# A change to a kernel

A Trainium2 kernel in raw Bass. Each change is traced through the code before it is run; then its result is given, and at the end why.

## The inputs

From the reference program:

~~~python
D_MODEL = 1024
BATCH = 1
SEQ = 256
DEPTH = 1
GRID_W = 64
CTX_LEN = 256
N_MIXERS = 4
N_MOD = 6
EPS = 1e-6
FFN_HIDDEN = -(-8 * D_MODEL // (3 * 256)) * 256
GLA_HEADS = 4
GLA_QK = D_MODEL // 2
GLA_VD = D_MODEL
GLA_DK = GLA_QK // GLA_HEADS
GLA_DV = GLA_VD // GLA_HEADS
GLA_RANK = 16
GLA_GATE_NORM = 16.0
GLA_CHUNK = 64
GLA_IN = 2 * GLA_QK + GLA_VD + D_MODEL + 2 * GLA_RANK
HY_SHORT = 3
HY_BANDS = 16
HY_EMB = 1 + 2 * HY_BANDS
HY_FILTER_DIM = 64
HY_DECAY_TARGET = 1e-2
HY_FAST_DECAY = 0.3
HY_SLOW_DECAY = 1.5
ML_HEADS = 4
ML_INNER = 2 * D_MODEL
ML_DH = ML_INNER // ML_HEADS
ML_BLOCK = 4
ML_NBLOCKS = ML_INNER // ML_BLOCK
ML_CONV = 3
ML_CHUNK = 64
S5_GROUP = 16
S5_GROUPS = D_MODEL // S5_GROUP
S5_STATE = 64
S5_DT_MIN = 1e-3
S5_DT_MAX = 1e-1
N_GLA = (DEPTH + 3) // N_MIXERS
N_HY = (DEPTH + 2) // N_MIXERS
N_ML = (DEPTH + 1) // N_MIXERS
N_S5 = DEPTH // N_MIXERS
DEPTH_2 = 2
HEAD_DIM = 64
ROPE_THETA = 10000.0
RMS_EPS = 1e-6
QBLK = 128
NEG_INF = -1e30
def setup_inputs(seed=0):
    out = dict(first_inputs(seed))
    for name, value in second_inputs(seed + 1).items():
        if name != "x":
            out[name + "_2"] = value
    return out
def setup_inputs(seed=0):
    import zlib
    import numpy as np
    out = dict(_drawn_inputs(seed))
    spreads = {}
    factors = {'gla_norm_g': 5.087, 'ev_q_norm_2': 7.09, 'ev_kv_norm_2': 3.753}
    for name, (base, spread) in spreads.items():
        noise = np.random.default_rng([zlib.crc32(name.encode()), seed]).standard_normal(out[name].shape)
        drawn = base * np.exp(spread * noise) if base else spread * noise
        out[name] = jnp.asarray(drawn.astype(out[name].dtype))
    for name, factor in factors.items():
        out[name] = (out[name] * factor).astype(out[name].dtype)
    return out
~~~

## The kernel

This version passes the check below. Parts that the changes do not touch are left out, as marked.

~~~python
from contextlib import ExitStack
import numpy as np
import concourse.bass as bass
from concourse import mybir
ACT = mybir.ActivationFunctionType
ALU = mybir.AluOpType
F32 = mybir.dt.float32
F32R = mybir.dt.float32r
BF16 = mybir.dt.bfloat16
U32 = mybir.dt.uint32
AX = mybir.AxisListType.X
P = 128
SEQ = 256
NT = SEQ // P
D = 1024
KD = D // P
EPS = 1e-6
GRID = 64
GH, GDK, GDV, RANK, CHUNK = 4, 128, 256, 16, 64
GLA_QK, GLA_V = GH * GDK, GH * GDV
# ... lines 21 to 25 left out
HD = 64
# ... lines 27 to 30 left out
MLP_RING = 4
# ... lines 32 to 35 left out
C_ID, C_GM, C_NM, C_MR, C_OM, C_OR, C_PM = 0, 128, 384, 896, 1024, 2048, 2304
C_ALL = 2816
VA_C, VA_CC, VA_NG, VA_MB, VA_QN, VA_KN, VA_BG, VA_N = 0, 8, 16, 48, 96, 98, 99, 107
VB_MIX, VB_MLP, VB_N = 0, 16, 32
SLOT = 2048
SLOTS = 5
# ... lines 42 to 48 stand in the diff
    c[:, C_ID:C_ID + P] = np.eye(P)
    j, i = np.meshgrid(np.arange(P), np.arange(P), indexing="ij")
# ... lines 51 to 72 left out
    for t in range(NT):
        rows = slice(t * P, t * P + P)
# ... lines 75 to 80 left out
def program(nc, a, out):
    with ExitStack() as ctx:
# ... lines 83 to 86 left out
        bank = [ctx.enter_context(nc.psum_tensor(f"bank{i}", [P, 512], F32)) for i in range(8)]
# ... lines 88 to 94 left out
        work = area("work", 21504)
        hTs = area("hT", 4096)
        res = sb("residual", [P, NT, D])
        xn = sb("normed", [P, NT, D])
# ... lines 99 to 102 left out
        eff = sb("eff", [P, 5, KD])
        silc = sb("silc", [P, KD, 32])
        wglr = sb("wglr", [P, KD, 2 * RANK])
        gnrow = sb("gnrow", [P, GDV])
        stat = sb("stat", [P, 192])
        zero = sb("zero", [P, 512], BF16)
# ... lines 109 to 113 left out
        ident = consts[:, C_ID:C_ID + P]
        eps = stat[:, 90:91]
        def view(t, at, *dims):
            n = 1
            for d in dims:
                n *= d
            v = t[:, at:at + n]
            if len(dims) == 2:
                return v.rearrange("p (a b) -> p a b", b=dims[1])
            if len(dims) == 3:
                return v.rearrange("p (a b c) -> p a b c", b=dims[1], c=dims[2])
            if len(dims) == 4:
                return v.rearrange("p (a b c d) -> p a b c d", b=dims[1], c=dims[2], d=dims[3])
            return v
# ... lines 128 to 144 left out
        sT = view(work, 12288, 2, 2, 4, P)
        qT = view(work, 14336, GH, SEQ)
        vG = view(work, 15360, 4, GLA_V)
        rG = view(work, 19456, NT, D)
        keT = view(hTs, 0, 2, GH, 4, P)
        reset = work[:, 19200:21504]
        states = view(work, 4096, 2, 2, GH, GDV)
        og = view(work, 0, NT, D)
        oT = view(hTs, 2048, KD, SEQ)
# ... lines 154 to 162 stand in the diff
        act_s = view(work, 19456, 2, 512)
        hT2 = [view(over(f"hT_{w}", "hT", 2048 * i, 2048), 0, KD, SEQ) for i, w in enumerate(("high", "low"))]
        mid2 = [view(over(f"hidden_{w}", "work", 17408 + 1024 * i, 1024), 0, 2, 512) for i, w in enumerate(("high", "low"))]
        ffU = [[over(f"ffn_up{j}_{w}", "work", at + 2048 * i, 2048) for i, w in enumerate(("high", "low"))]
               for j, at in enumerate((10240, 0))]
        ffD = [[over(f"ffn_down{j}_{w}", "work", at + 4096 + 1024 * i, 1024) for i, w in enumerate(("high", "low"))]
# ... lines 169 to 194 left out
        odT = view(work, 12800, KD, SEQ)
# ... lines 196 to 198 left out
        omask = view(consts, C_OM, NT, 512)
        orope = view(consts, C_OR, NT, 2, HD)
# ... lines 201 to 210 stand in the diff
            c_ps c_std c_ready cT_ps cT_act cT_dve kpe_ready qk_ps qk_act qk_dve vn_ps vn_act vn_dve
            mk_ps mk_out mv_ps mv_out mq_ps mq_rot mqT_ps mqT_out bias_ready
# ... lines 213 to 219 left out
        def plan(key, at, parts, free, ring=None):
            e = Load()
            size = sum(int(np.prod(sh)) for _, sh, _ in parts)
            assert at + size <= POOL, key
            e.at, e.size, e.parts, e.free = at, size, parts, free
            name = ring or f"w_{key}"
            if name not in landed:
                landed[name] = [sem(name), 0]
            landed[name][1] += 16 * len(parts)
            e.sem, e.value = landed[name][0], landed[name][1]
            e.after = {}
            for b in loads:
                if b.at < at + size and at < b.at + b.size:
                    e.after[b.free[0]] = max(b.free[1], e.after.get(b.free[0], 0))
            loads.append(e)
            return e
        def pv(e, i=0):
            off, sh, _ = e.parts[i]
            return view(pool, e.at + off, *sh)
        mod_v = a["mod_w"][0].rearrange("(k p) (s c) -> p k s c", p=P, c=512)
# ... lines 240 to 251 left out
        L = {}
# ... lines 253 to 270 left out
        for c in range(len(GLA_CHUNKS)):
            ring_weights(c)
# ... lines 273 to 284 stand in the diff
        L["c"] = plan("ev_c", 12288, [(0, (KD, 416), evin[:, :, 1536:1952])], ("c_ps", 2), ring="w_ring0")
        for i in range(4):
            L["qk", i] = plan(f"ev_qk{i}", (15616, 0, 2048, 4096)[i], [(0, (KD, 256), evin[:, :, 256 * i:256 * i + 256])], ("qk_ps", 2 * i + 2), ring=f"w_ring{i + 1}")
        L["va"] = plan("ev_v", 6144, [(0, (KD, 512), evin[:, :, 1024:1536])], ("vn_ps", 2), ring="w_ffn0")
        L["ukv"] = plan("ev_ukv", 10240, [(0, (1, 1024), ukv)], ("mv_ps", 2), ring="w_ffn1")
        L["uq"] = plan("ev_uq", 11264, [(0, (2, 768), uq)], ("mq_ps", 4), ring="w_ffn2")
        for i in range(2):
            L["eo", i] = plan(f"ev_out{i}", [8192, 12288][i], [(0, (4, D), evo[:, 4 * i:4 * i + 4, :])], ("out_used", i + 3),
                              ring=f"w_ffn{i + 3}")
        def plan_mlp(l):
            L["mlp", l] = []
            for st in range(MLP_RING * MLP_LOOPS):
                L["mlp", l].append(plan(f"mlp{l}_{st}", 4096 * ((st + 2 * l) % MLP_RING),
                                        [(0, (KD, 256), w1v[l][:, :, st, :]), (2048, (2, D), w2v[l][:, st, :, :])],
                                        ("loD_ready", FFC + 16 * l + st + 1),
                                        ring=f"w_mlp{st % MLP_RING}"))
# ... lines 301 to 304 left out
        for i in range(2):
            L["oo", i] = plan(f"od_out{i}", [0, 4096][i], [(0, (4, D), odo[:, 4 * i:4 * i + 4, :])], ("out_used", i + 5),
                              ring=f"w_ring{i}")
# ... lines 308 to 336 left out
        def _(sp):
            def fetch(e):
                for name, value in e.after.items():
                    sp.wait_ge(s[name], value)
                for off, sh, src in e.parts:
                    sp.dma_start(view(pool, e.at + off, *sh), src).then_inc(e.sem, 16)
            def fetch_ring(bundles, ring, parts_of):
# ... lines 344 to 346 left out
                with sp.Fori(0, rounds - 1) as i:
                    for j in range(ring):
                        e = bundles[j]
                        sp.wait_ge(s[e.free[0]], i * ring + e.free[1])
                        for (off, sh, _), src in zip(e.parts, parts_of(i + 1, j)):
                            sp.dma_start(view(pool, e.at + off, *sh), src).then_inc(e.sem, 16)
                for e in bundles[rounds * ring:]:
                    fetch(e)
            sp.dma_start(consts[:, 0:P], a["consts"][:, 0:P]).then_inc(s["consts_loaded"], 16)
            sp.wait_ge(s["c_loaded"], 32)
            for key in early:
# ... lines 358 to 365 stand in the diff
                fetch(L[key])
            fetch_ring(L["mlp", 0], MLP_RING, lambda r, j: (w1v[0][:, :, r * MLP_RING + j, :], w2v[0][:, r * MLP_RING + j, :, :]))
            fetch_ring(L["od"], 3, lambda m, g: [odin[:, :, g, j, m, :] for j in range(3)])
            fetch(L["oo", 0])
            fetch(L["oo", 1])
            fetch_ring(L["mlp", 1], MLP_RING, lambda r, j: (w1v[1][:, :, r * MLP_RING + j, :], w2v[1][:, r * MLP_RING + j, :, :]))
            for t in range(NT):
                for h in range(2):
                    sp.wait_ge(s["out_ready"], 2 * t + h + 1)
                    sp.dma_start(out[0, t * P:t * P + P, 512 * h:512 * h + 512], xn[:, t, 512 * h:512 * h + 512]).then_inc(s["stored"], 16)
            sp.wait_ge(s["stored"], 16 * 2 * NT)
        @block.gpsimd
        def _(g):
            g.memset(silc[:, :, :], 0.0).then_inc(s["silc_zeroed"], 1)
            g.memset(wgate, 0.0).then_inc(s["pool_zeroed"], 1)
            g.memset(zero[:, :], 0.0).then_inc(s["zero_ready"], 1)
            g.wait_ge(s["pool_zeroed"], 1)
            for z in range(2):
                for copy in range(4):
                    lo = 2 * RANK * copy + RANK * z
# ... lines 386 to 388 left out
            g.dma_start(skew, a["ev_rpb_2"].rearrange("o h r c -> o (h r c)").to_broadcast([GRID, RPB])).then_inc(s["table_copied"], 16)
            g.wait_ge(s["gain_loaded"], 16)
            g.wait_ge(s["silu_r"], 4)
            for t in range(NT):
                for h in range(GH):
                    v = rG[:, t, GDV * h:GDV * h + GDV]
                    g.tensor_tensor(v, v, gnrow[:, :], ALU.mult).then_inc(s["gr_ready"], 1)
# ... lines 396 to 406 left out
            for h in range(NA_H):
                g.tensor_tensor(nabias[:, h], nabias[:, h], na_mask, ALU.add).then_inc(s["bias_ready"], 1)
# ... lines 409 to 411 left out
        def _(act):
# ... lines 413 to 419 left out
            for at, src in [(VB_MIX, a["norm_mix_2"]), (VB_MLP, a["norm_mlp_2"])]:
                act.dma_start(hTs[at:at + 16, 2 * P:3 * P], src.rearrange("o (r p) -> (o r) p", p=P)).then_inc(s["vecs_loaded"], 16)
# ... lines 422 to 429 left out
            def mod_copy(i):
                act.wait_ge(s["mod_rows"], i + 1)
                if i >= 2:
                    act.wait_ge(s["mod_turned"], i - 1)
                act.activation(slice_rows(i), slice_bank(i, 0)[:, :], ACT.Copy).then_inc(s["mod_copied"], 1)
            def norm_stats(n, src, ready, count, before=None):
                junk = work[:, 0:D] if n < 2 else work[:, 20480:20480 + D]
                for t in range(NT if before else 0):
                    before(t)
                for t in range(NT):
                    act.wait_ge(ready, count if n < 2 else count - 1 + t)
                    at = NS + 6 * n + t
                    chain(act.activation(junk, src[:, t, :], ACT.Square, accum_out=stat[:, at:at + 1]))
                    act.activation(stat[:, at + 2:at + 3], stat[:, at:at + 1], ACT.Sqrt, bias=eps, scale=1.0 / D).then_inc(s["std_ready"], 1)
            def norm_evac(n, dst, gain, shift, order=by_sma, split=False):
                for b in (0, 2):
                    act.wait_ge(s["xT_ps"], 4 * n + b + 1)
                    for k in (2 * b, 2 * b + 1):
                        src = turned_bank(n, b)[:, 256 * (k - 2 * b):256 * (k - 2 * b) + 256]
                        ins = act.activation(by_sma(dst(k)), order(src), ACT.Identity, scale=gain(k),
                                             bias=shift(k) if shift else 0.0)
                    ins.then_inc(s["hT_act"], 1)
                    if split:
                        for k in (2 * b, 2 * b + 1):
                            src = turned_bank(n, b)[:, 256 * (k - 2 * b):256 * (k - 2 * b) + 256]
                            ins = act.activation(by_sma(hT2[0][:, k, :]), order(src), ACT.Identity, scale=gain(k),
                                                 bias=shift(k) if shift else 0.0)
# ... lines 457 to 477 left out
            act.wait_ge(s["eff_ready"], 2)
            norm_evac(0, lambda k: hT_all[:, k, 0:256], lambda k: eff[:, 0, k:k + 1], lambda k: mods[:, k, 1:2])
            norm_evac(1, lambda k: hT_all[:, k, 256:512], lambda k: eff[:, 1, k:k + 1], lambda k: mods[:, k, 0:1])
            def gla_split_high(c):
                e = L[GLA_CHUNKS[c]]
                act.wait_ge(e.sem, e.value)
                if c >= 2:
                    act.wait_ge(s[GLA_USED[c - 2][0]], GLA_USED[c - 2][1])
                act.activation(gla_high[c % 2][:, :], pool[:, e.at:e.at + SLOT], ACT.Copy).then_inc(s["gla_hi"], 1)
            act.wait_ge(s["hT_act"], 4)
            act.wait_ge(s["hT_dve"], 4)
            for half in range(2):
                act.activation(gla_hT[0][:, 2048 * half:2048 * half + 2048], work[:, 15104 + 2048 * half:17152 + 2048 * half], ACT.Copy)\
                   .then_inc(s["gla_hT_hi"], 1)
# ... lines 492 to 503 left out
            for z in range(2):
                act.activation(G2[:, z], G2[:, z], ACT.Ln, bias=1.0).then_inc(s["gate_ln"], 1)
            gla_split_high(2)
            mod_copy(4)
            def gate_exponents(z):
# ... lines 509 to 511 left out
                act.activation(kd[:, z], G2[:, z, :, 256:512], ACT.Exp, scale=-1.0 / GATE_NORM).then_inc(s["exp_b"], 1)
                act.activation(decay[:, 32 * z:32 * z + 32], bend[:, 32 * z:32 * z + 32], ACT.Exp, scale=1.0 / GATE_NORM)\
                   .then_inc(s["decay_ready"], 1)
            def gate_to_end(z):
                act.wait_ge(s["d_ready"], 2 * z + 2)
                act.activation(G1[:, z], G1[:, z], ACT.Exp, scale=1.0 / GATE_NORM).then_inc(s["exp_d"], 1)
            gla_split_high(3)
            mod_copy(5)
            gate_exponents(0)
# ... lines 521 to 535 stand in the diff
                   .then_inc(s["silu_r"], 1)
            for zh in range(1, 8, 2):
                act.wait_ge(s["keT_ps"], zh + 1)
                act.activation(keT[:, zh // GH, zh % GH], bank[zh % 4][:, :].rearrange("p (t d) -> p t d", t=4), ACT.Copy)\
# ... lines 540 to 551 stand in the diff
                    for k in (2 * b, 2 * b + 1):
                        ins = act.activation(order(dst[:, k, :]), by_sma(bank[4 + b][:, 256 * (k - 2 * b):256 * (k - 2 * b) + 256]), ACT.Copy)
# ... lines 554 to 556 left out
            act.wait_ge(s["og_ready"], 2)
            high(ffU[0][0], ffn[0], 0, ffn[0].value, "hiU_ready")
            high(ffD[0][0], ffn[0], 2048, ffn[0].value, "hiD_ready")
            def y_stats(n, t):
                act.wait_ge(*((s["y_half"], n + 1) if t == 0 else y_done(n)))
                for b in (2 * t, 2 * t + 1):
                    chain(act.activation(xn[:, t, 512 * (b % 2):512 * (b % 2) + 512], bank[b][:, :], ACT.Square, accum_out=stat[:, 32 + b:33 + b]))
# ... lines 564 to 571 stand in the diff
            def ffn_step(f, j, n_up, n_down, landed_at):
                act.wait_ge(s["ff_ps"], f + 1)
# ... lines 574 to 599 left out
            act.activation(stat[:, 44:46], stat[:, 40:42], ACT.Sqrt, bias=eps, scale=1.0 / QR).then_inc(s["c_std"], 1)
            act.activation(stat[:, 46:48], stat[:, 42:44], ACT.Sqrt, bias=eps, scale=1.0 / KVR).then_inc(s["c_std"], 1)
# ... lines 602 to 607 left out
            for k in range(2):
                act.activation(cT[:, k, :], bank[4][:, 256 * k:256 * k + 256], ACT.Copy,
                               scale=vecA[:, VA_QN + k:VA_QN + k + 1]).then_inc(s["cT_act"], 1)
# ... lines 611 to 617 left out
            def exp_unit(u, j, halves, scale, col):
# ... lines 619 to 622 left out
                for h in range(halves):
                    src = score[:, j % 2, h * w:h * w + w] if scale == 1.0 else bank[3 + j % 2][:, h * w:h * w + w]
                    ins = act.activation(prob[:, j % 2, h * w:h * w + w], src, ACT.Exp, scale=scale,
                                         bias=stat[:, 48 + 2 * (j % 4) + h:49 + 2 * (j % 4) + h], accum_out=col(h))
# ... lines 627 to 742 left out
        def _(dve):
# ... lines 744 to 746 left out
            dve.tensor_copy(vecA[:, 0:VA_NG], bank[4][:, 0:VA_NG]).then_inc(s["vec_cols"], 1)
            def norm_scale(n, src, dst, before=None):
                at = NS + 6 * n
                for t in range(NT if before else 0):
                    before(t)
                for t in range(NT):
                    dve.wait_ge(s["std_ready"], STD_AT[n] + t + 1)
                    chain(dve.reciprocal(stat[:, at + 4 + t:at + 5 + t], stat[:, at + 2 + t:at + 3 + t]))
                    if n > 1 and t == 0:
                        dve.wait_ge(s["xT_ps"], 4 * n)
                    if n == 7:
                        for h in range(2):
                            half = slice(512 * h, 512 * h + 512)
                            dve.scalar_tensor_tensor(out=dst[:, t, half], in0=src[:, t, half], scalar=stat[:, at + 4 + t:at + 5 + t],
                                                     in1=frow[:, half], op0=ALU.mult, op1=ALU.mult).then_inc(s["out_ready"], 1)
                    else:
                        dve.tensor_scalar(dst[:, t, :], src[:, t, :], stat[:, at + 4 + t:at + 5 + t], None, ALU.mult)\
                           .then_inc(s["xn_ready"], 1)
# ... lines 765 to 787 left out
            def mod_reduce(i):
                dve.wait_ge(s["mod_turned"], i + 1)
                v = slice_bank(i, 1)[:, :].rearrange("p (c g q) -> p c q g", c=4, g=4)[:, :, 0:2, :]
                cols = mods[:, 4 * i:4 * i + 4, :]
                chain(dve.tensor_reduce(cols, v, AX, ALU.add))
                bias = vecA[:, VA_MB + 4 * i:VA_MB + 4 * i + 4].unsqueeze(2).to_broadcast([P, 4, 2])
                dve.tensor_tensor(cols, cols, bias, ALU.add).then_inc(s["mod_cols"], 1)
            def eff_scale(i, m, j, g):
                dve.scalar_tensor_tensor(out=eff[:, i, :], in0=mods[:, KD * m:KD * m + KD, j], scalar=1.0,
                                         in1=vecA[:, VA_NG + KD * g:VA_NG + KD * g + KD], op0=ALU.add, op1=ALU.mult)\
                   .then_inc(s["eff_ready"], 1)
            dve.wait_ge(s["vec_ps"], 2)
            dve.tensor_copy(vecA[:, VA_NG:VA_N], bank[6][:, 0:VA_N - VA_NG]).then_inc(s["vec_cols"], 1)
            dve.wait_ge(s["vec_ps"], 3)
            dve.tensor_copy(vecB[:, :], bank[7][:, 0:VB_N]).then_inc(s["vec_cols"], 1)
# ... lines 803 to 825 left out
            def proj(j):
# ... lines 827 to 832 left out
                else:
                    half, tile = (j - 8) // 4, (j - 8) % 4
# ... lines 835 to 859 left out
            def decayed(z):
                dve.wait_ge(s["exp_b"], 2 * z + 2)
                dve.wait_ge(s["proj_out"], 8)
# ... lines 863 to 892 left out
            decayed(0)
            decayed(1)
# ... lines 895 to 921 stand in the diff
                    dve.wait_ge(s["sT_ps"], 2 * z + u + 1)
                    mask = consts[:, C_GM + P * z:C_GM + P * z + P].bitcast(U32).unsqueeze(1).to_broadcast([P, 4, P])
                    dve.copy_predicated(sT[:, z, u], mask, bank[4 + 2 * z + u][:, :].rearrange("p (a i) -> p a i", a=4))\
                       .then_inc(s["sT_ready"], 1)
                for zh in (4 * z, 4 * z + 2):
                    dve.wait_ge(s["keT_ps"], zh + 1)
                    dve.tensor_copy(keT[:, zh // GH, zh % GH], bank[zh % 4][:, :].rearrange("p (t d) -> p t d", t=4))\
                       .then_inc(s["keT_dve"], 1)
            for j in range(4):
                for z in range(2):
                    dve.wait_ge(s["upd_ps"], 2 * j + z + 1)
                    if j == 0 and z == 0:
                        dve.wait_ge(s["decay_ready"], 2)
                    if j >= 2:
                        dve.wait_ge(s["inter_ps"], j - 1)
                    if j and z == 0:
                        dve.wait_ge(s["state_ready"], 2 * j)
                    for h in range(GH):
                        upd = bank[4 + 2 * z + h // 2][:, GDV * (h % 2):GDV * (h % 2) + GDV]
# ... lines 941 to 943 left out
                        else:
                            col = 32 * z + 8 * h + 4 + lat_chunk(z, j - 1)
# ... lines 946 to 964 stand in the diff
                    for k in (2 * b, 2 * b + 1):
                        ins = dve.tensor_copy(order(dst[:, k, :]), by_sma(bank[4 + b][:, 256 * (k - 2 * b):256 * (k - 2 * b) + 256]))
# ... lines 967 to 969 left out
            low_weights(ffU[0], ffn[0], 0, "hiU_ready", 1, "loU_ready")
            low_weights(ffD[0], ffn[0], 2048, "hiD_ready", 1, "loD_ready")
# ... lines 972 to 979 stand in the diff
                                                 op0=ALU.mult, op1=ALU.mult)
                    w.then_inc(s["dve_chain"], 1)
                    chain.k += 1
# ... lines 983 to 989 stand in the diff
                whole, hi, lo = act_s[:, j % 2, 0:n], mid2[0][:, j % 2, 0:n], mid2[1][:, j % 2, 0:n]
                chain(dve.tensor_tensor(whole, *product, ALU.mult))
                chain(dve.tensor_copy(hi, whole))
                low(lo, whole, hi, "ff_mid")
# ... lines 994 to 1006 left out
                for j in range(FF_RING):
                    ffn_step(i * FF_RING + (FF_RING + j), j, True, True)
# ... lines 1009 to 1014 stand in the diff
            def rotate(dst, src, table, heads, w, tmp, last):
                n = heads * w
                a0, b0 = tmp[:, 0, 0:n].rearrange("p (h d) -> p h d", d=w), tmp[:, 1, 0:n]
                cos = table[:, 0, :].unsqueeze(1).to_broadcast([P, heads, w])
# ... lines 1019 to 1021 left out
                dve.tensor_tensor(b0.rearrange("p (h c d) -> p h c d", c=2, d=w // 2), sw,
                                  sin.unsqueeze(1).to_broadcast([P, heads, 2, w // 2]), ALU.mult).then_inc(s["dve_chain"], 1)
# ... lines 1024 to 1058 left out
            def neg_max(u, j, src, halves, scale, addend):
# ... lines 1060 to 1062 left out
                if addend is not None:
# ... lines 1064 to 1067 left out
                    dve.tensor_reduce(dst, sc, AX, ALU.max, negate=True).then_inc(s["max_ready"], 1)
# ... lines 1069 to 1212 left out
        def _(pe):
            mm = pe.matmul
# ... lines 1215 to 1218 left out
            pe.transpose(bank[4][:, 0:VA_NG], hTs[0:VA_NG, 0:P], ident[0:VA_NG, 0:VA_NG]).then_inc(s["vec_ps"], 1)
            def turn_tokens(n, src):
                for t in range(NT):
                    pe.wait_ge(s["xn_ready"], 2 * n + t + 1)
                    if t == 0 and n == 1:
                        pe.wait_ge(s["mod_cols"], 4)
# ... lines 1225 to 1230 left out
            def turn_raw(n, order=None):
                for t in range(NT):
                    pe.wait_ge(s["res_ready"], 2 * (n - 2) + t + 1)
# ... lines 1234 to 1242 left out
                pe.wait_ge(s["hT_dve"], 2 * n + 2)
            def mod_slice(i):
# ... lines 1245 to 1254 stand in the diff
                if i >= 2:
                    pe.wait_ge(s["mod_cols"], i - 1)
                for c in range(4):
                    ins = pe.transpose(slice_bank(i, 1)[:, P * c:P * c + P], slice_rows(i)[:, P * c:P * c + P], ident)
                ins.then_inc(s["mod_turned"], 1)
            pe.wait_ge(s["vecs_loaded"], 16 * 7)
            n = VA_N - VA_NG
            pe.transpose(bank[6][:, 0:n], hTs[0:n, P:2 * P], ident[0:n, 0:n]).then_inc(s["vec_ps"], 1)
            pe.transpose(bank[7][:, 0:VB_N], hTs[0:VB_N, 2 * P:3 * P], ident[0:VB_N, 0:VB_N]).then_inc(s["vec_ps"], 1)
            pe.wait_ge(s["silu_done"], 2)
            pe.wait_ge(s["vec_cols"], 3)
# ... lines 1266 to 1277 left out
            for k in range(KD):
                lo = 32 * (k % 4)
# ... lines 1280 to 1283 left out
            for zh in range(8):
                if zh >= 4:
                    pe.wait_ge(s["gate_in"], zh - 3)
                mm(bank[zh % 4][:, :], wgate[:, P * zh:P * zh + P], glrT, start=True, stop=True).then_inc(s["gate_ps"], 1)
# ... lines 1288 to 1298 left out
            def gla_bank_free(j):
                if j >= 4:
                    pe.wait_ge(s["proj_out"], j - 3)
            def gla_chunk(c):
                pe.wait_ge(s["gla_lo"], c + 1)
                key, e = GLA_CHUNKS[c], L[GLA_CHUNKS[c]]
                raw_pair = (gla_high[c % 2], gla_low[e.at // SLOT])
                if c < 4:
                    w = [view(x, 0, KD, 256) for x in raw_pair]
                    for half in range(2):
                        gla_bank_free(2 * c + half)
                        gla_part(w, 2 * c + half, 0, KD, slice(0, 512) if c < 2 else slice(256, 512), slice(P * half, P * half + P))\
                            .then_inc(s["proj_ps"], 1)
                    return
                w = [view(x, 0, 4, 512) for x in raw_pair]
                _, i, half = key
                j0, tiles, tok = (8 + 4 * i, 4, 0) if key[0] == "v" else (16 + 2 * i, 2, 256)
                for tile in range(tiles):
# ... lines 1317 to 1319 left out
                    if half:
                        ins.then_inc(s["proj_ps"], 1)
                if not half:
                    ins.then_inc(s["half_used"], 1)
            pe.wait_ge(s["gla_hT_lo"], 2)
# ... lines 1325 to 1336 left out
            pe.wait_ge(s["silu_r"], 4)
            pe.wait_ge(s["kd_ready"], 4)
            pe.wait_ge(s["ke_ready"], 2)
            pe.wait_ge(s["proj_out"], 16)
            for z in range(2):
                for u in range(2):
                    for h in range(2):
                        for t in range(NT):
                            ins = mm(bank[4 + 2 * z + u][:, P * (2 * h + t):P * (2 * h + t) + P],
                                     kd[:, z, 2 * u + h, P * t:P * t + P], qd[:, z, 2 * u + h, P * t:P * t + P],
# ... lines 1347 to 1353 stand in the diff
                        pe.wait_ge(s["keT_act"] if zh % 2 else s["keT_dve"], (zh - 4) // 2 + 1)
                    for t in range(4):
                        ins = pe.transpose(bank[zh % 4][:, P * t:P * t + P], G1[:, z, h, P * t:P * t + P], ident)
                    ins.then_inc(s["keT_ps"], 1)
            pe.wait_ge(s["sT_ready"], 4)
            pe.wait_ge(s["keT_act"], 4)
            pe.wait_ge(s["keT_dve"], 4)
            def context_state(z):
# ... lines 1362 to 1365 left out
                ins.then_inc(s["upd_ps"], 1)
            def state_updates(j):
                pe.wait_ge(s["state_ready"], 2 * j)
                for h in range(GH):
                    for z in range(2):
                        ch = 4 + lat_chunk(z, j - 1)
                        lo = CHUNK * (ch % 2)
                        ins = mm(bank[4 + 2 * z + h // 2][:, GDV * (h % 2):GDV * (h % 2) + GDV], keT[lo:lo + CHUNK, z, h, ch // 2, :],
                                 vG[lo:lo + CHUNK, ch // 2, GDV * h:GDV * h + GDV], start=True, stop=True)
                        if h == GH - 1:
                            ins.then_inc(s["upd_ps"], 1)
            def from_states(j):
                pe.wait_ge(s["state_ready"], 2 * j + 2)
                for h in range(GH):
                    for z in range(2):
                        cl = lat_chunk(z, j)
# ... lines 1382 to 1413 stand in the diff
                    pe.wait_ge(s["ogT_dve"], 2 * n + 2)
                def part(e, i, b, kk):
                    k = 4 * i + kk
                    return mm(bank[b][:, :], srcT[:, k, P * (b // 2):P * (b // 2) + P], pv(e)[:, kk, 512 * (b % 2):512 * (b % 2) + 512],
                              start=(k == 0), stop=(k == KD - 1))
# ... lines 1419 to 1426 left out
                for b in range(4):
                    for kk in range(4):
                        ins = part(e, 1, b, kk)
# ... lines 1430 to 1448 stand in the diff
                    mm(bank[b][:, :], zero[:, 0:P], zero[:, :], start=True, stop=False, skip_group_check=True)
            zero_banks()
            def split_mm(out_, left, right, start, stop, running=False):
                flag = {"skip_group_check": True} if running or not (start or stop) else {}
                mm(out_, left[0], right[0], start=start, stop=False, **flag)
                mm(out_, left[0], right[1], start=False, stop=False, **flag)
# ... lines 1455 to 1483 left out
                ffn_down(f0 + (n - 1), n - 1, last)
            ffn_round(0, FF_RING)
# ... lines 1486 to 1491 stand in the diff
            landed_wait(e)
            for t in range(NT):
                for k in range(KD):
                    ins = mm(bank[4 + t][:, 0:416], hT[:, k, P * t:P * t + P], pv(e)[:, k, :], start=(k == 0), stop=(k == KD - 1))
# ... lines 1496 to 1541 left out
            for t in range(NT):
                mm(bank[4 + t][:, :], cT[:, 2, P * t:P * t + P], wk[:, :, NOPE:], start=True, stop=True).then_inc(s["mv_ps"], 1)
# ... lines 1544 to 1552 left out
            def ev_scores(u):
                if u >= 2:
                    pe.wait_ge(s["prob_ready"], u - 1)
                for t in range(NT):
                    if u < NA_H:
                        lo = HD * (u % 2)
# ... lines 1559 to 1654 left out
            def od_scores(u, par, t):
                pe.wait_ge(s["prob_ready"], u)
                for g, (at, k0, n) in enumerate([(0, 256, 256), (256, 256 + P * t, P), (384, 256 + P * t, P)]):
                    for h in range(2):
                        lo = HD * h
# ... lines 1660 to 1669 left out
            def od_attend(u, par, t, n):
# ... lines 1671 to 1673 left out
                for b, (g, tile) in enumerate([(0, 0), (0, 1), (1, t), (2, t)]):
                    for h in range(2):
                        lo = HD * h
# ... lines 1677 to 1726 left out
def kernel(**inputs):
# ... lines 1728 to 1739 left out
    args["consts"] = nc.dram_tensor("in_consts_dram", table.shape, F32, kind="ExternalInput").ap()
# ... lines 1741 to 1744 left out
~~~

## The check

Each version is built for the chip and then run in the instruction-level simulator with its race detector on. The run must end, and the outputs must be finite and agree with the reference within bounds. A version can fail by a data race, a semaphore race, a deadlock, NaN or inf, wrong values, a read of memory that it has not written, or a refusal by the build. The simulator fills memory that was never written with NaN and refuses most reads of bytes that still belong to an earlier tile. The race detector takes semaphore waits and drains, with what follows from them, as order. Queue order serves between TensorE's matmuls and transposes, except in the row-tile case below; on another engine it does not order a compute instruction's write after an earlier compute instruction's read, whatever the distance. It also counts as data races, when nothing orders them, two engines on one PSUM bank and 32-partition quadrant, reads included; two matmuls from different row tiles of one tiling mode into one bank and quadrant; and two Pool instructions in which different Q7 cores both read or both write the same 16 partitions, the cores being counted from each operand's start partition. A wait on an engine's compute instruction covers its earlier compute instructions. Most reads of SBUF or PSUM bytes last written under another tensor's name are refused, padding included.

## Change 1, to the kernel above

~~~diff
--- before.py
+++ after.py
@@ -42,7 +42,7 @@
 GLA_CHUNKS = [("k", 0), ("k", 1), ("q", 0), ("q", 1)] + [(x, i, half) for x in "vr" for i in range(2) for half in range(2)]
 GLA_USED = [("proj_ps", 2), ("proj_ps", 4), ("proj_ps", 6), ("proj_ps", 8), ("half_used", 1), ("proj_ps", 12), ("half_used", 2),
             ("proj_ps", 16), ("half_used", 3), ("proj_ps", 18), ("half_used", 4), ("proj_ps", 20)]
-LATE_AFTER = {0: (4,), 1: (5,), 3: (6,), 4: (7,), 5: (8,), 6: (9,), 7: (10,), 9: (11,)}
+LATE_AFTER = {0: (4,), 1: (5,), 5: (6,), 7: (7,)}
 POOL = 18432
 def constants():
     c = np.zeros((P, C_ALL), np.float32)
@@ -154,9 +154,14 @@
         ogT = view(work, 2048, KD, SEQ)
         rows = view(work, 6144, 2, D)
         def slice_rows(i):
-            return work[:, 4096 + 512 * (i % 2):4608 + 512 * (i % 2)] if i < 4 else xn[:, 0, 512 * (i % 2):512 * (i % 2) + 512]
+            at = 512 * (i % 2)
+            return work[:, 4096 + at:4608 + at] if i < 4 else xn[:, 0, at:at + 512] if i < 8 else hTs[:, at:at + 512]
         def slice_bank(i, turned):
-            return bank[(4 if i < 4 else 0) + 2 * turned + i % 2]
+            return bank[(0 if 4 <= i < 8 else 4) + 2 * turned + i % 2]
+        def slice_weights(i, k):
+            if i == 10:
+                return view(work, 16384, KD, 512)[:, k, :]
+            return pv(L["mod", i, k // 4])[:, k % 4, :]
         hT = view(hTs, 0, KD, SEQ)
         normT = view(work, 16384, KD, SEQ)
         act_a = view(work, 16384, 2, 512)
@@ -201,10 +206,10 @@
         place = view(consts, C_PM, NT, SEQ)
         gmask = consts[:, C_GM:C_GM + 2 * P].bitcast(U32).rearrange("p (z i) -> p z i", z=2)
         names = """c_loaded vecs_loaded consts_loaded x_loaded ctx_loaded small_loaded gain_loaded gate_w_loaded table_copied bias_loaded final_loaded stored
-            pool_zeroed zero_ready silc_zeroed dve_init vec_ps vec_cols silu_done mod_rows mod_copied mod_turned mod_cols eff_ready
+            pool_zeroed zero_ready silc_zeroed dve_init vec_ps vec_cols silu_done mod_rows mod_loaded mod_copied mod_turned mod_cols eff_ready
             std_ready mean_ready root_ready place_ps place_ready xn_ready xT_ps hT_act hT_dve
             glr_ps glr_ready gate_ps gate_in gate_ln gate_sum exp_b decay_ready d_ready exp_d kd_ready ke_ready
-            gla_hT_hi gla_hT_lo gla_hi gla_lo half_used proj_ps proj_out silu_r gr_ready keT_ps keT_act keT_dve sT_ps sT_ready upd_ps state_ready inter_ps o_ps o_std og_ready
+            gla_hT_hi gla_hT_lo gla_hi gla_lo half_used proj_ps proj_out silu_r gr_ready keT_ps keT_act keT_dve sT_ps sT_ready upd_ps state_ready inter_ps o_ps o_sq o_sum o_std og_ready
             ogT_ps ogT_act ogT_dve rows_ps rows_ready y_half y_std res_ready
             hiU_ready loU_ready hiD_ready loD_ready od_hi od_lo hT_hi hT_lo
             ff_ps ff_act ff_mid
@@ -273,12 +278,22 @@
             for i in LATE_AFTER.get(c, ()):
                 ring_slice(i)
         early = list(L)
+        for i in (8, 9):
+            for half in range(2):
+                L["mod", i, half] = plan(f"mod{i}_{half}", 4096 * (i - 8) + 2048 * half,
+                                         [(0, (4, 512), mod_v[:, 4 * half:4 * half + 4, i, :])], ("mod_rows", i + 1),
+                                         ring=f"w_ring{2 * half + i - 8}")
         plan("gla_split", 10240, [(0, (8192,), None)], ("proj_ps", 20))
         for i in range(2):
             L["go", i] = plan(f"gla_out{i}", [8192, 12288][i], [(0, (4, D), gout[:, 4 * i:4 * i + 4, :])], ("out_used", i + 1))
         FB = 3072
         L["ffn"] = []
         for f in range(FFC):
+            if f == 2:
+                for half in range(2):
+                    L["mod", 11, half] = plan(f"mod11_{half}", 8192 + 2048 * half,
+                                              [(0, (4, 512), mod_v[:, 4 * half:4 * half + 4, 11, :])], ("mod_rows", 12),
+                                              ring=f"w_ring{half}")
             L["ffn"].append(plan(f"ffn{f % FF_RING}", FB * (f % FF_RING),
                                  [(0, (KD, P), fin[:, :, 0, f, :]), (1024, (KD, P), fin[:, :, 1, f, :]),
                                   (2048, (D,), fout[:, f, :])], ("loD_ready", f + 1), ring=f"w_ffn{f % FF_RING}"))
@@ -358,8 +373,15 @@
                 fetch(L[key])
                 if key == ("v", 0, 1):
                     sp.dma_start(consts[:, P:], a["consts"][:, P:]).then_inc(s["consts_loaded"], 16)
+            for i in (8, 9):
+                for half in range(2):
+                    fetch(L["mod", i, half])
             for i in range(2):
                 fetch(L["go", i])
+            sp.wait_ge(s["og_ready"], 2)
+            sp.dma_start(view(work, 16384, KD, 512), mod_v[:, :, 10, :]).then_inc(s["mod_loaded"], 16)
+            for half in range(2):
+                fetch(L["mod", 11, half])
             fetch_ring(L["ffn"], FF_RING, lambda r, j: (fin[:, :, 0, r * FF_RING + j, :], fin[:, :, 1, r * FF_RING + j, :],
                                                      fout[:, r * FF_RING + j, :]))
             for key in ["c", ("qk", 0), ("qk", 1), ("qk", 2), ("qk", 3), "va", "ukv", "uq", ("eo", 0), ("eo", 1)]:
@@ -521,15 +543,16 @@
             gate_to_end(0)
             gla_split_high(4)
             gla_split_high(5)
-            mod_copy(6)
             gate_exponents(1)
             gate_to_end(1)
-            for c in range(6, 10):
-                gla_split_high(c)
-                mod_copy(c + 1)
+            gla_split_high(6)
+            gla_split_high(7)
+            mod_copy(6)
+            gla_split_high(8)
+            gla_split_high(9)
+            mod_copy(7)
             gla_split_high(10)
             gla_split_high(11)
-            mod_copy(11)
             for j in range(4):
                 act.wait_ge(s["proj_ps"], 17 + j)
                 act.activation(rG[:, j % 2, 512 * (j // 2):512 * (j // 2) + 512], bank[4 + j][:, :], ACT.Silu)\
@@ -540,12 +563,14 @@
                    .then_inc(s["keT_act"], 1)
             act.activation(stat[:, 92:93], eps, ACT.Sqrt)
             act.wait_ge(s["o_ps"], 1)
+            for b in range(4):
+                act.activation(work[:, 12288 + 512 * b:12800 + 512 * b], bank[b][:, :], ACT.Square).then_inc(s["o_sq"], 1)
             for t in range(NT):
-                for h in range(GH):
-                    chain(act.activation(work[:, 20480 - 5 * 1024:20480 - 5 * 1024 + GDV],
-                                         bank[2 * t + h // 2][:, GDV * (h % 2):GDV * (h % 2) + GDV], ACT.Square,
-                                         accum_out=stat[:, 16 + 4 * t + h:17 + 4 * t + h]))
-            act.activation(stat[:, 24:32], stat[:, 16:24], ACT.Sqrt, bias=eps, scale=1.0 / GDV).then_inc(s["o_std"], 1)
+                act.wait_ge(s["o_sum"], 2 * t + 2)
+                act.activation(stat[:, 24 + 4 * t:28 + 4 * t], stat[:, 16 + 4 * t:20 + 4 * t], ACT.Sqrt, bias=eps, scale=1.0 / GDV)\
+                   .then_inc(s["o_std"], 1)
+            mod_copy(8)
+            mod_copy(9)
             def turn_evac(n, dst, order):
                 for b in (0, 2):
                     act.wait_ge(s["ogT_ps"], 4 * n + b + 1)
@@ -564,8 +589,13 @@
                 chain(act.activation(stat[:, 36 + t:37 + t], stat[:, 33 + 2 * t:34 + 2 * t], ACT.Identity, bias=eps, scale=1.0 / D))
                 act.activation(stat[:, 38 + t:39 + t], stat[:, 32 + 2 * t:33 + 2 * t], ACT.Sqrt, bias=stat[:, 36 + t:37 + t], scale=1.0 / D)\
                    .then_inc(s["y_std"], 1)
-            norm_stats(2, res, s["res_ready"], 2, before=lambda t: y_stats(0, t))
-            act.wait_ge(s["eff_ready"], 5)
+            def late_stats(t):
+                y_stats(0, t)
+                if t:
+                    mod_copy(10)
+                    mod_copy(11)
+            norm_stats(2, res, s["res_ready"], 2, before=late_stats)
+            act.wait_ge(s["eff_ready"], 4)
             norm_evac(2, lambda k: normT[:, k, :], lambda k: eff[:, 2, k:k + 1], lambda k: mods[:, 3 * KD + k, 0:1], split=True)
             act.wait_ge(s["out_used"], 2)
             high(ffU[1][0], ffn[1], 0, ffn[1].value, "hiU_ready")
@@ -895,27 +925,23 @@
             dve.wait_ge(s["ke_ready"], 2)
             dve.wait_ge(s["kd_ready"], 4)
             chain(dve.memset(work[:, 12288:14336], 0.0))
-            mod_reduce(6)
             gla_split_low(6)
             for j in range(8, 12):
                 proj(j)
             gla_split_low(7)
-            mod_reduce(7)
+            mod_reduce(6)
             gla_split_low(8)
-            mod_reduce(8)
             for j in range(12, 16):
                 proj(j)
             gla_split_low(9)
-            mod_reduce(9)
+            mod_reduce(7)
             gla_split_low(10)
-            mod_reduce(10)
             gla_split_low(11)
-            mod_reduce(11)
-            dve.wait_ge(s["mod_cols"], 12)
-            eff_scale(2, 4, 0, 2)
-            for i, m, g in ((3, 2, 1), (4, 5, 3)):
+            def eff_gate(i, m, g):
                 dve.tensor_tensor(eff[:, i, :], mods[:, KD * m:KD * m + KD, 0], vecA[:, VA_NG + KD * g:VA_NG + KD * g + KD],
                                   ALU.mult).then_inc(s["eff_ready"], 1)
+            dve.wait_ge(s["mod_cols"], 6)
+            eff_gate(3, 2, 1)
             dve.wait_ge(s["consts_loaded"], 32)
             for z in range(2):
                 for u in range(2):
@@ -946,19 +972,31 @@
                             ins = dve.scalar_tensor_tensor(out=new, in0=states[:, (j - 1) % 2, z, h, :], scalar=decay[:, col:col + 1],
                                                            in1=upd, op0=ALU.mult, op1=ALU.add)
                     ins.then_inc(s["state_ready"], 1)
+            def square_sums(b):
+                dve.wait_ge(s["o_sq"], b + 1)
+                dve.tensor_reduce(stat[:, 16 + 2 * b:18 + 2 * b], work[:, 12288 + 512 * b:12800 + 512 * b].rearrange("p (h d) -> p h d", h=2),
+                                  AX, ALU.add).then_inc(s["o_sum"], 1)
+            def gate_copy(n):
+                for b in range(2):
+                    dve.wait_ge(s["rows_ps"], 2 * n + b + 1)
+                    dve.tensor_copy(rows[:, n, 512 * b:512 * b + 512], bank[6 + b][:, :]).then_inc(s["rows_ready"], 1)
             for b in range(4):
-                dve.wait_ge(s["rows_ps"], b + 1)
-                dve.tensor_copy(rows[:, b // 2, 512 * (b % 2):512 * (b % 2) + 512], bank[4 + b][:, :]).then_inc(s["rows_ready"], 1)
-            dve.wait_ge(s["o_std"], 1)
-            chain(dve.reciprocal(stat[:, 8:16], stat[:, 24:32]))
+                square_sums(b)
             dve.wait_ge(s["gr_ready"], 8)
             for t in range(NT):
+                dve.wait_ge(s["o_std"], t + 1)
+                chain(dve.reciprocal(stat[:, 8 + 4 * t:12 + 4 * t], stat[:, 24 + 4 * t:28 + 4 * t]))
                 for h in range(GH):
                     ins = dve.scalar_tensor_tensor(out=og[:, t, GDV * h:GDV * h + GDV],
                                                    in0=bank[2 * t + h // 2][:, GDV * (h % 2):GDV * (h % 2) + GDV],
                                                    scalar=stat[:, 8 + 4 * t + h:9 + 4 * t + h],
                                                    in1=rG[:, t, GDV * h:GDV * h + GDV], op0=ALU.mult, op1=ALU.mult)
                 ins.then_inc(s["og_ready"], 1)
+                if t == 0:
+                    gate_copy(0)
+            mod_reduce(8)
+            mod_reduce(9)
+            dve.wait_ge(s["mod_cols"], 10)
             def turn_evac(n, dst, order):
                 for b in (1, 3):
                     dve.wait_ge(s["ogT_ps"], 4 * n + b + 1)
@@ -972,8 +1010,7 @@
             def gated_update(n, t):
                 dve.wait_ge(s["y_std"], 2 * n + t + 1)
                 chain(dve.reciprocal(stat[:, 86 + t:87 + t], stat[:, 38 + t:39 + t]))
-                if n == 0:
-                    dve.wait_ge(s["rows_ready"], 4)
+                dve.wait_ge(s["rows_ready"], 2 * n + 2)
                 for h in range(2):
                     w = dve.scalar_tensor_tensor(out=xn[:, t, 512 * h:512 * h + 512], in0=bank[2 * t + h][:, :],
                                                  scalar=stat[:, 86 + t:87 + t], in1=rows[:, n, 512 * h:512 * h + 512],
@@ -983,7 +1020,13 @@
                 dve.wait_ge(s["dve_chain"], chain.base + chain.k)
                 dve.tensor_tensor(res[:, t, :], res[:, t, :], xn[:, t, :], ALU.add).then_inc(s["res_ready"], 1)
                 dve.wait_ge(s["res_ready"], 2 * n + t + 1)
-            norm_scale(2, res, xn, before=lambda t: gated_update(0, t))
+            def late_update(t):
+                gated_update(0, t)
+                if t:
+                    mod_reduce(10)
+                    mod_reduce(11)
+            eff_scale(2, 4, 0, 2)
+            norm_scale(2, res, xn, before=late_update)
             norm_evac(2, lambda k: normT[:, k, :], lambda k: eff[:, 2, k:k + 1], lambda k: mods[:, 3 * KD + k, 0:1], split=True)
             low_weights(ffU[1], ffn[1], 0, "hiU_ready", 2, "loU_ready")
             def split_hidden(j, n, product):
@@ -1009,6 +1052,9 @@
             chain.leave(FF_LOOPS - 1)
             for f in range(FF_LOOPS * FF_RING, FFC):
                 ffn_step(f, f % FF_RING, f + 2 < FFC, f + 1 < FFC)
+            dve.wait_ge(s["mod_cols"], 12)
+            eff_gate(4, 5, 3)
+            gate_copy(1)
             norm_scale(3, res, xn, before=lambda t: gated_update(1, t))
             norm_evac(3, lambda k: hT[:, k, :], lambda k: vecB[:, VB_MIX + k:VB_MIX + k + 1], None)
             chain(dve.memset(kpe[:, :, 0:NOPE], 0.0))
@@ -1245,10 +1291,12 @@
                 if i >= 2:
                     pe.wait_ge(s["mod_copied"], i - 1)
                 for k in range(KD):
-                    if k % 4 == 0:
+                    if i == 10:
+                        pe.wait_ge(s["mod_loaded"], 16)
+                    elif k % 4 == 0:
                         landed_wait(L["mod", i, k // 4])
                     lo = 32 * (k % 4)
-                    ins = mm(slice_bank(i, 0)[lo:lo + 32, :], silc[:, k, :], pv(L["mod", i, k // 4])[:, k % 4, :], start=(k < 4), stop=(k >= 4))
+                    ins = mm(slice_bank(i, 0)[lo:lo + 32, :], silc[:, k, :], slice_weights(i, k), start=(k < 4), stop=(k >= 4))
                 ins.then_inc(s["mod_rows"], 1)
             def mod_turn(i):
                 pe.wait_ge(s["mod_copied"], i + 1)
@@ -1347,7 +1395,7 @@
                                      start=True, stop=True)
                     ins.then_inc(s["sT_ps"], 1)
                 if z == 0:
-                    pe.wait_ge(s["mod_cols"], 12)
+                    pe.wait_ge(s["mod_cols"], 8)
                 for h in range(GH):
                     zh = GH * z + h
                     if zh >= 4:
@@ -1382,32 +1430,38 @@
                         lo = CHUNK * (cl % 2)
                         ins = mm(bank[2 * (cl // 2) + h // 2][lo:lo + CHUNK, GDV * (h % 2):GDV * (h % 2) + GDV],
                                  qd[:, z, h, CHUNK * cl:CHUNK * cl + CHUNK], states[:, j % 2, z, h, :],
-                                 start=False, stop=False, skip_group_check=True)
-                ins.then_inc(s["inter_ps"], 1)
+                                 start=False, stop=(j == 3), skip_group_check=True)
+                ins.then_inc(s["o_ps" if j == 3 else "inter_ps"], 1)
+            def in_chunk(h, banks):
+                for b in banks:
+                    for z in range(2):
+                        ins = mm(bank[b][:, GDV * h:GDV * h + GDV], sT[:, z, b % 2, 2 * h + b // 2, :],
+                                 vG[:, 2 + b // 2, GDV * (2 * (b % 2) + h):GDV * (2 * (b % 2) + h) + GDV], start=(h == 0 and z == 0), stop=False,
+                                 skip_group_check=True)
             context_state(0)
             context_state(1)
-            for t in range(NT):
-                for u in range(2):
-                    for h in range(2):
-                        for z in range(2):
-                            mm(bank[2 * t + u][:, GDV * h:GDV * h + GDV], sT[:, z, u, 2 * h + t, :],
-                               vG[:, 2 + t, GDV * (2 * u + h):GDV * (2 * u + h) + GDV], start=(h == 0 and z == 0), stop=False,
-                               skip_group_check=True)
-            for j in range(4):
-                if j < 3:
-                    state_updates(j + 1)
-                from_states(j)
-            pe.wait_ge(s["zero_ready"], 1)
-            for b in range(4):
-                ins = mm(bank[b][:, 0:512], zero[:, 0:P], zero[:, :], start=False, stop=True, skip_group_check=True)
-            ins.then_inc(s["o_ps"], 1)
-            def turn_mixed(n, src):
-                for b in range(4):
-                    for k in (2 * b, 2 * b + 1):
-                        for t in range(NT):
+            in_chunk(0, range(4))
+            state_updates(1)
+            from_states(0)
+            in_chunk(1, (0, 1))
+            state_updates(2)
+            from_states(1)
+            in_chunk(1, (2, 3))
+            state_updates(3)
+            from_states(2)
+            from_states(3)
+            mod_slice(8)
+            mod_slice(9)
+            def turn_mixed(n, src, ready=None):
+                for t in range(NT):
+                    if ready:
+                        pe.wait_ge(s[ready], t + 1)
+                    for b in range(4):
+                        for k in (2 * b, 2 * b + 1):
                             ins = pe.transpose(bank[4 + b][:, 256 * (k - 2 * b) + P * t:256 * (k - 2 * b) + P * t + P],
                                                src[:, t, P * k:P * k + P], ident)
-                    ins.then_inc(s["ogT_ps"], 1)
+                        if t == NT - 1:
+                            ins.then_inc(s["ogT_ps"], 1)
             def out_product(n, keys, srcT):
                 if n < 2:
                     pe.wait_ge(s["ogT_act"], 2 * n + 2)
@@ -1430,19 +1484,26 @@
                     if b == 1:
                         ins.then_inc(s["y_half"], 1)
                 ins.then_inc(s["out_used"], 1)
-            def gate_rows():
-                pe.wait_ge(s["eff_ready"], 5)
-                for b in range(4):
+            def gate_rows(n):
+                pe.wait_ge(s["eff_ready"], 3 + 2 * n)
+                for b in range(2):
                     for k in range(4):
-                        kk = 4 * (b % 2) + k
-                        ins = mm(bank[4 + b][:, P * k:P * k + P], eff[:, 3 + b // 2, kk:kk + 1].to_broadcast([P, P]), ident,
+                        kk = 4 * b + k
+                        ins = mm(bank[6 + b][:, P * k:P * k + P], eff[:, 3 + n, kk:kk + 1].to_broadcast([P, P]), ident,
                                  start=True, stop=True)
                     ins.then_inc(s["rows_ps"], 1)
-            gate_rows()
-            pe.wait_ge(s["rows_ready"], 4)
-            pe.wait_ge(s["og_ready"], 2)
-            turn_mixed(0, og)
+            gate_rows(0)
+            pe.wait_ge(s["rows_ready"], 2)
+            mod_turn(8)
+            mod_turn(9)
+            pe.wait_ge(s["mod_cols"], 10)
+            turn_mixed(0, og, "og_ready")
             out_product(0, [("go", 0), ("go", 1)], ogT)
+            mod_slice(10)
+            mod_slice(11)
+            mod_turn(10)
+            mod_turn(11)
+            pe.wait_ge(s["mod_cols"], 12)
             turn_tokens(2, xn)
             def zero_banks():
                 for b in range(4):
@@ -1486,6 +1547,7 @@
             with pe.Fori(0, FF_LOOPS - 1) as i:
                 ffn_round(i * FF_RING + FF_RING, FF_RING)
             ffn_round(FF_LOOPS * FF_RING, FFC - FF_LOOPS * FF_RING, last=True)
+            gate_rows(1)
             turn_tokens(3, xn)
             hT_wait(3)
             e = L["c"]
~~~

### Trace

1. Hunks in order.
 - `LATE_AFTER` keeps slices 4 to 7 in the GLA ring; 8 to 11 leave it.
 - `slice_rows`: slices 8+ use `hTs[:, 0:1024]`. `slice_bank`: slices 8+ use banks 4/5, turned 6/7. `slice_weights`: slice 10 is read from `work` 16384.
 - Semaphores `mod_loaded`, `o_sq`, `o_sum` are added.
 - Plans: slices 8 and 9 at pool 0..8192 on `w_ring{2*half+i-8}`; slice 11 at 8192..12288 on `w_ring{half}`.
 - SP: fetches slices 8, 9, go, then 10 (after `og_ready` 2), then 11.
 - ACT: copies move; `Square` goes to `work` 12288..14336; `o_std` is per tile; `late_stats` is added.
 - DVE: reductions move; `eff_gate`, `square_sums`, `gate_copy` and `late_update` are added.
 - PE: the in-chunk product is split, the zero matmuls are removed, `gate_rows(n)` uses banks 6/7, and late slices are added.

2. GLA-phase order. ACT runs `gla_split_high(7)` before `mod_copy(6)`; the former needs `GLA_USED[5]` = `proj_ps` 12, chunk 5. `mod_copy(7)` follows `gla_split_high(9)`, which needs `proj_ps` 16, chunk 7. `LATE_AFTER` places slices 6 and 7 after chunks 5 and 7. DVE does `gla_split_low(6)` and `(7)` before `mod_reduce(6)`, and `(9)` before `mod_reduce(7)`. No cycle shows; the PE interleaving (lines 1325 to 1336) is left out. `mod_cols` 8 before the keT transposes matches slices 0 to 7.

3. In-chunk accumulation. `in_chunk(0, range(4))` has `start=(h == 0 and z == 0)`, so each bank is cleared once, before any `from_states`. Columns 256..511 then have clear bits; whichever of `from_states` and `in_chunk(1)` arrives first overwrites and the rest add. By the Trainium skill's PSUM page the bits go by quadrant × column, and 64-row outputs cover whole quadrants. The indices `b % 2`, `b // 2` reproduce u and t. The closing stop now covers only the halves named by `from_states(3)`; the skill says `last_mm` has no observable effect. Values hold.

4. `inter_ps` now reaches 3; DVE needs `j - 1` ≤ 2. `o_ps` is incremented once, at j = 3, and ACT waits for 1. Closed.

5. Was `zero_ready` the only order for `zero`? Its printed PE wait is removed and `zero_banks()` still reads `zero`. The memset precedes Pool's `gr_ready` products; DVE waits `gr_ready` 8, then raises `og_ready`; PE waits for that in `turn_mixed`. Closed by that chain.

6. Squares over `sT` (12288..14336). ACT waits `o_ps`, raised after every PE read of `sT`. DVE waits `o_sq` b+1, ACT waits `o_sum`, and DVE waits `o_std` before rereading the banks, so ACT and DVE do not meet in one bank. Columns 16+2b..17+2b match 16+4t+h. Closed.

7. Slices 8 and 9. Bank 4 held state updates; `from_states(3)` waits `state_ready` 8, so DVE has read it. `mod_copy(8)` writes `hTs[:, 0:512]` over `keT`, after `mod_rows` 9, itself behind all `keT` reads on PE. `gate_rows(0)` uses banks 6/7 with `eff_ready` 3 (two scales and `eff_gate(3, 2, 1)`); `rows_ready` 2 precedes `mod_turn(8)`. `mod_cols` 10 precedes `turn_mixed`. `gate_copy(0)` sits between the two `og` tiles and needs only PE work that does not wait for `og`. Closed.

8. Slices 10 and 11. DMA into `work` 16384..20480 waits `og_ready` 2, past the reads of `vG` and `rG`. The norm's junk begins at 20480. Slice 11 waits `out_used` 1 through the go overlap; ffn[2] at 6144..9216 waits `mod_rows` 12. ACT's `high(ffU[0][0], ffn[0], ...)` waits for ffn[0], which SP issues after slice 11; this depends on `out_product(0)` and not on `mod_copy(10)`, so no cycle. `mod_copy(10)` follows `y_stats(0, 1)`, `mod_reduce(10)` follows `gated_update(0, 1)`, and `turn_tokens(2)` waits `mod_cols` 12. `eff_ready` reaches 4 before `norm_evac(2)` and 5 before `gate_rows(1)`; the counts agree.

9. Semaphores of the new pool loads. (8,0) is at 0 on `w_ring0`; (8,1) at 2048 on `w_ring2`; (9,0) at 4096 on `w_ring1`; (9,1) at 6144 on `w_ring3`. Slot and ring numbers differ for two. `e.after` looks only at overlapping bytes, not at the semaphore. Is the last waiter on `w_ring2` done when (8,1) is issued?

10. Ring layout. `SLOTS = 5` of 2048 words fill 0..10240. The assignment lines (253 to 270) are left out; a cyclic one is assumed. Bundles: slices 0 to 3 take 0..7, c0 is 8, slice 4 is 9 and 10, c1 11, slice 5 12 and 13, c2 to c5 14..17, slice 6 18 and 19, c6 20, c7 21, slice 7 22 and 23, c8 to c11 24..27. Modulo 5 the last holders are: slot 0 c9, slot 1 c10, slot 2 c11, slot 3 half of slice 7, slot 4 c8.

11. With rings numbered by slot, (8,1) waits for slot 1: c10, `half_used` 4. It then increments `w_ring2`, the semaphore of c11. The waiter for c11 is ACT: `act.wait_ge(e.sem, e.value)` in `gla_split_high(11)`. Does `half_used` 4 imply that this wait has passed? PE chunk 10 waits `gla_lo` 11, hence `gla_hi` 11, which ACT raises in `gla_split_high(10)`, before it reaches `gla_split_high(11)`. DVE's steps up to `gla_split_low(10)` do not need c11 either. SP's earlier wait, `proj_ps` 18 for c9, is older still. Nothing orders them.

12. So ACT's wait for c11 can be met by increments of (8,1) while part of c11 is still in flight. The Trainium skill's DMA page warns of exactly this: two DMAs in flight on one semaphore, where a later DMA's engine completions fill the count. Issue order on SP does not help, as completion is not FIFO per issuing engine. (9,0) on `w_ring1` is safe: slot 2 waits c11, and c10 is already consumed. Slice 11 on `w_ring0`/`w_ring1` is safe after `out_used` 1.

13. Weighing. Data order, banks, counts and cycles close in steps 2 to 8. The one open access is the increment of `w_ring2` by (8,1), unordered with ACT's wait for c11. It rests on the ring names following the slots, whose lines are left out; otherwise the version could pass. The forecast is a semaphore race.

Verdict before the run: it fails with a semaphore race (chance of passing: 40 in 100).

### Result

The version failed with a semaphore race.

~~~text
SemaphoreRace: SP (I-161) increments semaphore 230:w_ring2 from 96 to 112 and is not ordered after Activation (I-979)'s wait for it >= 96, which can be met by SP (I-153) (incremented it to 96) and also by this update: on hardware the wait may pass after either.
~~~

## Trying a fix

Steps 11 and 12 found it: I-161 is load `(8,1)`, taking `w_ring2` from 96 to 112; I-153 is c11's load, and I-979 is ACT's wait for 96 in `gla_split_high(11)`. Each of the four loads needs the semaphore of its own slot.

~~~diff
--- before.py
+++ after.py
@@ -283,5 +283,5 @@
                 L["mod", i, half] = plan(f"mod{i}_{half}", 4096 * (i - 8) + 2048 * half,
                                          [(0, (4, 512), mod_v[:, 4 * half:4 * half + 4, i, :])], ("mod_rows", i + 1),
-                                         ring=f"w_ring{2 * half + i - 8}")
+                                         ring=f"w_ring{2 * (i - 8) + half}")
         plan("gla_split", 10240, [(0, (8192,), None)], ("proj_ps", 20))
         for i in range(2):
~~~

Load `(8,1)` moves to `w_ring1` behind `half_used` 4, so c10's waits have passed; `(9,0)` moves to `w_ring2` behind `proj_ps` 20, so c11's have. Slice 11 still reuses rings 0 and 1 after `out_used` 1, past the slice 8 waits. No count or space total grows. The remaining risk is a fault hidden by this one, such as the accumulation groups whose closing stop covers only part of each bank. Chance of passing: 80 in 100.

The patched version passed the check.

The pass confirms that the reported race is gone and that the check finds no later fault behind it, the partial closing stop included; the patched version was not run on a chip. The patch cures the fault, adds no wait and gives up no part of the change. The cause's "Each of the four loads needs" is too strong: `(8,0)` and `(9,1)` already had their slot's semaphore, and step 12 found `(9,0)` safe on `w_ring1`. It has to leave that semaphore only because `(8,1)` moves there, since `proj_ps` 20 does not cover PE's wait for `(8,1)` in `mod_slice(8)`. Its c11 reading rests on left-out slot lines, which the message's 96 fits.

## Why change 1 failed

The deciding rule is the checker's: an update must be ordered after a wait that it can also meet, or after the increments which that wait counted. The second order is missing too, since nothing before the new load waits for the last chunk to land.

Before the change, slices 8 to 11 were loaded within the GLA ring, where slot and semaphore likely went together, so the wait that freed a slot also covered the last wait on its semaphore.

On a chip ACT could read a partly landed chunk, so harm is possible; not run.

The trace in hindsight. Step 11 decided it, and it holds: `half_used` 4 does not cover ACT's wait for the last chunk.

Step 10 rested on left-out lines with a cyclic assignment "assumed". The message's 96 fits that assignment, with bundle 27 the sixth on slot 2. So do the ids: from I-153 to I-161 there are eight, which would fit three waits and a DMA for each half of slice 8. Step 2's PE interleaving and step 11's statement about DVE's splits also rest on left-out lines: the order of the later `gla_split_low` calls is printed, but not the body of `gla_split_low`. The patched version keeps the accesses that steps 3 to 8 closed, and it passed.

To carry over. When DMA loads are given reused semaphores, check for each load that the waits before it prove either that the previous waiter on that semaphore has passed or that the increments it counts have all arrived; a wait that only frees the destination bytes need not prove this where slot and semaphore do not go together.
